# A change to a kernel

A Trainium2 kernel in Tile. Each change is traced through the code before it is run; then its result is given, and at the end why.

## The inputs

From the reference program:

~~~python
D_MODEL = 2048
BATCH = 1
SEQ = 512
DEPTH = 1
CHUNK = 64
LEFT_CHUNKS = 8
BAND = LEFT_CHUNKS + 1
N_HEADS = 16
HEAD_DIM = 64
ATTN_WIDTH = N_HEADS * HEAD_DIM
MAX_REL = 128
POOL_WINDOWS = (2, 4, 8, 16)
N_POOL_GROUPS = len(POOL_WINDOWS)
POOL_WIDTH = D_MODEL // 2
POOL_GROUP = POOL_WIDTH // N_POOL_GROUPS
IN_WIDTH = 3 * ATTN_WIDTH + POOL_WIDTH + 2 * D_MODEL
D_FF = ((8 * D_MODEL + 3 * 256 - 1) // (3 * 256)) * 256
EPS = 1e-6
NEG_INF = -1e30
kernel_name = "hybrid_chunk_attn_pool_gated_block"
_drawn_inputs = setup_inputs
def setup_inputs(seed: int = 0) -> dict:
    key = jax.random.key(seed)
    ks = jax.random.split(key, 16)
    f32 = jnp.float32
    def nrm(k, shape, fan_in):
        return jax.random.normal(k, shape, f32) * (fan_in ** -0.5)
    def gain(k, shape):
        return 1.0 + 0.02 * jax.random.normal(k, shape, f32)
    return {
        "x": jax.random.normal(ks[0], (BATCH, SEQ, D_MODEL), f32),
        "norm_mix": gain(ks[1], (DEPTH, D_MODEL)),
        "w_in": nrm(ks[2], (DEPTH, D_MODEL, IN_WIDTH), D_MODEL),
        "rel_bias": 0.1 * jax.random.normal(ks[3], (DEPTH, N_HEADS, 2 * MAX_REL + 1), f32),
        "pool_w": nrm(ks[4], (DEPTH, N_POOL_GROUPS, POOL_GROUP, POOL_GROUP), POOL_GROUP),
        "pool_scale": gain(ks[5], (DEPTH, POOL_WIDTH)),
        "w_branch_a": nrm(ks[6], (DEPTH, ATTN_WIDTH, D_MODEL), ATTN_WIDTH),
        "w_branch_b": nrm(ks[7], (DEPTH, POOL_WIDTH, D_MODEL), POOL_WIDTH),
        "w_out": nrm(ks[8], (DEPTH, D_MODEL, D_MODEL), D_MODEL),
        "norm_ffn": gain(ks[9], (DEPTH, D_MODEL)),
        "w_gate_up": nrm(ks[10], (DEPTH, D_MODEL, 2 * D_FF), D_MODEL),
        "w_down": nrm(ks[11], (DEPTH, D_FF, D_MODEL), D_FF),
        "norm_final": gain(ks[12], (D_MODEL,)),
    }
def setup_inputs(seed=0):
    import zlib
    import numpy as np
    out = dict(_drawn_inputs(seed))
    spreads = {}
    factors = {'norm_mix': 5.199,
     'rel_bias': 8.0,
     'pool_scale': 5.705,
     'norm_ffn': 14.193,
     'norm_final': 8.448}
    for name, (base, spread) in spreads.items():
        noise = np.random.default_rng([zlib.crc32(name.encode()), seed]).standard_normal(out[name].shape)
        drawn = base * np.exp(spread * noise) if base else spread * noise
        out[name] = __import__('jax').numpy.asarray(drawn.astype(out[name].dtype))
    for name, factor in factors.items():
        out[name] = (out[name] * factor).astype(out[name].dtype)
    return out
~~~

## The kernel

This version passes the check below. Parts that the changes do not touch are left out, as marked.

~~~python
import math
from collections import deque
from contextlib import ExitStack
import concourse.bass as bass
import concourse.tile as tile
from concourse import mybir
from concourse._compat import with_exitstack
from concourse.masks import make_identity
F32 = mybir.dt.float32
F32R = mybir.dt.float32r
AF = mybir.ActivationFunctionType
ALU = mybir.AluOpType
AX = mybir.AxisListType
P = 128
EPS = 1e-6
# ... lines 16 to 32 stand in the diff
    tc: tile.TileContext,
    x: bass.AP,
    norm_mix: bass.AP,
    w_in: bass.AP,
    rel_bias: bass.AP,
    pool_w: bass.AP,
    pool_scale: bass.AP,
    w_branch_a: bass.AP,
    w_branch_b: bass.AP,
    w_out: bass.AP,
    norm_ffn: bass.AP,
    w_gate_up: bass.AP,
    w_down: bass.AP,
    norm_final: bass.AP,
    out: bass.AP,
):
    nc = tc.nc
    _, S, D = x.shape
    NT = S // P
    KD = D // P
    H = rel_bias.shape[1]
    AW = w_branch_a.shape[1]
    DH = AW // H
    KA = AW // P
    PWID = w_branch_b.shape[1]
# ... lines 58 to 72 stand in the diff
        serial[0] += 1
        if pool is not None:
            return pool.tile([P, 512], dt, tag="b", name=f"{name}_{serial[0]}")
        return slots.tile([P, 512], dt, tag="t", name=f"{name}_{serial[0]}")
    def bank(kind):
        serial[0] += 1
        return psum.tile([P, 512], F32, tag=kind, name=f"ps{kind}_{serial[0]}", bufs=3 if kind == "d" else 5)
    mm = nc.tensor.matmul
    units = []
    def rows(w, r0, nk, c0, ncol):
        return w[r0:r0 + nk * P, c0:c0 + ncol].rearrange("(k p) c -> p k c", p=P)
    def add_panel(w, nk, c0, r0=0, cuts=None):
        k = 0
        for n in cuts or [KU] * (nk // KU):
            units.append((rows(w, r0 + k * P, n, c0, CU), n))
            k += n
# ... lines 89 to 117 stand in the diff
        i = state["use"]
        state["use"] += 1
        ready = i + (SPLIT if i >= len(FIRST_CUTS) else 2)
        hi_to(ready)
        if i < len(FIRST_CUTS):
            lo_to(ready)
# ... lines 124 to 130 stand in the diff
    def step():
        now, later[:] = list(later), []
        for fn in now:
            fn()
        since[0] += 1
        if waiting and since[0] >= spacing[0]:
            active.append(waiting.popleft())
            since[0] = 0
        for g in list(active):
            if next(g, "end") == "end":
                active.remove(g)
        for n in behind:
            lo_to(n)
            load_to(n + AHEAD)
        behind.clear()
    def drain():
        while active or waiting or later:
            step()
    def product(ps, wh, wl, ah, al, start, stop):
        mm(ps, wl, ah, start=start, stop=False)
        mm(ps, wh, ah, start=False, stop=False)
        mm(ps, wh, al, start=False, stop=stop)
    def panel(nk, ah, al, evac, before=None, kind="d"):
        banks = [bank(kind), bank(kind)]
        k0, half = 0, 0
        while k0 < nk:
            hi, lo, n = next_unit()
            for oc in range(2):
                if before is not None:
                    before(half)
                half += 1
                for k in range(n):
                    kk = k0 + k
                    c = slice(oc * P, (oc + 1) * P)
                    product(banks[oc], hi[:, k, c], lo[:, k, c], ah[kk], al[kk], kk == 0, kk == nk - 1)
                step()
                if k0 + n == nk:
                    evac(oc, banks[oc])
            k0 += n
    def split(src, name, scale=None, pool=None):
        h = slot(F32R, name + "h", pool)
        l = slot(F32R, name + "l", pool)
        if scale is None:
            nc.scalar.activation(h, src, AF.Copy)
            later.append(lambda: nc.vector.tensor_tensor(l, src, h.bitcast(F32), op=ALU.subtract))
        else:
            nc.scalar.activation(h, src, AF.Copy, scale=scale)
            later.append(lambda: nc.vector.scalar_tensor_tensor(
                l, src, scale, h.bitcast(F32), op0=ALU.mult, op1=ALU.subtract))
        return h, l
    def newton(y, a, t):
        nc.vector.tensor_tensor(t, y, y, op=ALU.mult)
        nc.vector.tensor_tensor(t, t, a, op=ALU.mult)
        nc.vector.tensor_scalar(y, y, -0.5, None, op0=ALU.mult)
        nc.vector.scalar_tensor_tensor(y, t, -3.0, y, op0=ALU.add, op1=ALU.mult)
    NB = AW // CU
    for i in range(NB):
        for part in range(3):
            add_panel(w_in, KD, part * AW + i * CU, cuts=FIRST_CUTS if i == part == 0 else None)
    for i in range(PWID // CU):
        add_panel(w_in, KD, 3 * AW + i * CU)
    GA, GB = 3 * AW + PWID, 3 * AW + PWID + D
    n_blk = D // CU
    b_order = [("g", 0), ("g", 1)] + [x for i in range(n_blk) for x in ((("y", i), ("g", i + 2)))]
    b_order = [x for x in b_order if x[1] < n_blk]
    for what, i in b_order:
        if what == "g":
            add_panel(w_in, KD, GB + i * CU)
        else:
            add_panel(w_branch_b, KB, i * CU)
# ... lines 201 to 239 stand in the diff
        if c != 1:
            load_to(min(AHEAD, c or 1))
    ident = const.tile([P, P], F32, name="ident")
    make_identity(nc, ident)
    warm = slot(mybir.dt.bfloat16, "warm")
# ... lines 245 to 252 stand in the diff
    nc.gpsimd.dma_start(rb_sb[:, 0:2 * MAX_REL + 1], rel_bias[0])
    nc.gpsimd.dma_start(grow2[0:KD], norm_ffn.rearrange("o (k p) -> (o k) p", p=P))
    nc.gpsimd.dma_start(grow2[KD:], pool_scale.rearrange("o (k p) -> (o k) p", p=P))
    w_ps = bank("d")
    for _ in range(WARM):
        mm(w_ps, warm[:, :P], warm, start=True, stop=True)
    gains = const.tile([P, 2 * KD + KB], F32, name="gains")
# ... lines 260 to 266 stand in the diff
        j = k * P - x_cols[c][0]
# ... lines 268 to 288 stand in the diff
            nc.vector.tensor_tensor_reduce(out=junk[:, :x_cols[c][1]], in0=xn[c][:, t], in1=xn[c][:, t], scale=1.0,
                                           scalar=0.0, op0=ALU.mult, op1=ALU.add, accum_out=ssq[:, t, c:c + 1])
            if t % 2:
                yield
    def row_rstd(ss, y, a, tmp):
        nc.vector.tensor_reduce(a, ss, axis=AX.X, op=ALU.add)
        nc.vector.tensor_scalar(a, a, 1.0 / D, EPS, op0=ALU.mult, op1=ALU.add)
        nc.scalar.activation(y, a, AF.Sqrt)
        nc.vector.reciprocal(y, y)
        newton(y, a, tmp)
    def first_norm(then):
        yield
        yield
        for c in range(len(x_cols)):
            yield from squares(c)
        row_rstd(ssq, rstd, small[:, 0], small[:, 1])
        yield
        ps = bank("a")
# ... lines 307 to 309 left out
        ps = bank("a")
# ... lines 311 to 315 left out
    last = 2 * MAX_REL
# ... lines 317 to 321 left out
    def evac_q(pair, ps):
        tmp = slot(F32, "qf")
# ... lines 324 to 327 left out
        def rest():
            nc.vector.tensor_tensor(qa[HIHALF], tmp[LOHALF], qa.bitcast(F32)[LOHALF], op=ALU.subtract)
            nc.vector.tensor_tensor(qb[LOHALF], tmp[HIHALF], qb.bitcast(F32)[HIHALF], op=ALU.subtract)
        later.append(rest)
        Q[2 * pair], Q[2 * pair + 1] = qa, qb
    def evac_k(pair, ps):
        tmp = slot(F32, "kf")
        nc.vector.tensor_tensor(tmp, ps, r_bc, op=ALU.mult)
        ka, kb, kl = slot(F32R, "ka"), slot(F32R, "kb"), slot(F32R, "kl")
# ... lines 337 to 340 left out
        def rest():
            nc.vector.tensor_tensor(kl[LOHALF], tmp[LOHALF], ka.bitcast(F32)[LOHALF], op=ALU.subtract)
            nc.vector.tensor_tensor(kl[HIHALF], tmp[HIHALF], kb.bitcast(F32)[HIHALF], op=ALU.subtract)
# ... lines 344 to 346 left out
    def panel_v(i, pool):
        banks = [bank("d"), bank("d")]
        k0 = 0
        while k0 < KD:
            hi, lo, n = next_unit()
            for b in range(2):
                for k in range(n):
                    kk = k0 + k
                    for t in (2 * b, 2 * b + 1):
                        o = banks[b][:, (t % 2) * CU:(t % 2 + 1) * CU]
                        tok = slice(t * P, (t + 1) * P)
                        first = kk == 0 and t % 2 == 0
                        final = kk == KD - 1
# ... lines 360 to 379 left out
    def attention(h):
        i, pair, odd = h // (CU // DH), h // 2, h % 2
        hh = h % (CU // DH)
# ... lines 383 to 385 left out
        nc.sync.dma_start(bias, bass.AP(tensor=rb_dram.tensor, offset=rb_dram.offset + h * BW + 1,
                                        ap=[[1, P], [1, 512]]))
# ... lines 388 to 390 left out
        ps = {}
        def scores(t):
# ... lines 393 to 397 left out
            tok = slice(t * P, (t + 1) * P)
# ... lines 399 to 467 left out
        done = 0
# ... lines 469 to 483 left out
    def turn_ahead(half):
        for k in X_TURNS.get(half, ()):
            turn_x(k)
    q0 = []
    def q0_evac():
        for m in range(2):
            evac_q(m, q0[m])
            yield
    midpool = ctx.enter_context(ExitStack())
    mid = None
    turn_x(0)
    lo_to(1)
    turn_x(1)
    norm_gen = first_norm(q0_evac)
    active.append(norm_gen)
# ... lines 499 to 505 stand in the diff
            xpool.close()
            mid = midpool.enter_context(tc.tile_pool(name="mid", bufs=N_SLOTS_B, reuse_waits="tile"))
        else:
            panel(KD, XH, XL, lambda oc, ps, i=i: evac_q(2 * i + oc, ps))
            panel(KD, XH, XL, lambda oc, ps, i=i: evac_k(2 * i + oc, ps))
        panel_v(i, mid)
        for h in range(CU // DH):
            waiting.append(attention(i * (CU // DH) + h))
    U = {}
# ... lines 515 to 521 stand in the diff
    YBH, YBL = {}, {}
    def pooling(g):
        w = WINDOWS[g]
        pw = slot(F32, "pw")
        nc.sync.dma_start(pw.rearrange("p (k e) -> p k e", k=2), pool_w[g].rearrange("(k p) e -> p k e", p=P))
        pwh, pwl = split(pw, "pw")
        yield
        dh, dl = [], []
        for j in range(2):
            u = U.pop(2 * g + j)
            prev, sh = u, 1
            while sh < w:
                s = slot(F32, "s")
                nc.vector.tensor_tensor(s[:, sh:], prev[:, sh:], prev[:, :512 - sh], op=ALU.add)
# ... lines 536 to 541 left out
            nc.vector.tensor_tensor(d[:, :w], d[:, :w], u[:, :w], op=ALU.subtract)
            a, b = split(d, "d")
            dh.append(a)
            dl.append(b)
            yield
        yield
        for e in range(2):
            ps = bank("a")
            for k in range(2):
                c = slice(k * 256 + e * P, k * 256 + (e + 1) * P)
                product(ps, pwh[:, c], pwl[:, c], dh[k], dl[k], k == 0, k == 1)
            m = 2 * g + e
            yield
            YBH[m], YBL[m] = split(ps, "yb", gains[:, 2 * KD + m:2 * KD + m + 1], mid)
            yield
# ... lines 557 to 563 stand in the diff
        nc.scalar.activation(SG[m], SG[m], AF.Sigmoid)
    def evac_b(m, ps):
        T[m] = SG.pop(m)
        nc.vector.tensor_tensor(T[m], ps, T[m], op=ALU.mult)
# ... lines 568 to 578 stand in the diff
            if i == 1:
                drain()
        else:
            panel(KB, YBH, YBL, lambda oc, ps, i=i: evac_b(2 * i + oc, ps))
    YAH, YAL = {}, {}
    def split_ya():
        for j in range(KA):
            YAH[j], YAL[j] = split(YA[j], "ya", pool=mid)
            if j % 2:
# ... lines 588 to 740 stand in the diff
def kernel(**inputs):
# ... lines 742 to 748 stand in the diff
        arrays[f"in_{name}"] = a
        args.append(nc.dram_tensor(f"in_{name}", a.shape, mybir.dt.from_np(a.dtype), kind="ExternalInput").ap())
    args.append(nc.dram_tensor("out_0", _OUT, F32, kind="ExternalOutput").ap())
    with tile.TileContext(nc) as tc:
        hybrid_block_kernel(tc, *args)
    r = run_bass_kernel_spmd(nc, [arrays], core_ids=[0])
    return r.results[0]["out_0"]
~~~

## The check

Each version is built for the chip and then run in the instruction-level simulator with its race detector on. The run must end, and the outputs must be finite and agree with the reference within bounds. A version can fail by a data race, a semaphore race, a deadlock, NaN or inf, wrong values, a read of memory that it has not written, or a refusal by the build. The simulator fills memory that was never written with NaN and refuses most reads of bytes that still belong to an earlier tile. Tile gives a tile its slot at its first write; tiles of one tag take their slots in the order in which the code first writes them, while other ready work may be reordered; a deadlock over slots is found when the kernel is built. The race detector takes semaphore waits and drains, with what follows from them, as order. Queue order serves between TensorE's matmuls and transposes, except in the row-tile case below; on another engine it does not order a compute instruction's write after an earlier compute instruction's read, whatever the distance. It also counts as data races, when nothing orders them, two engines on one PSUM bank and 32-partition quadrant, reads included; two matmuls from different row tiles of one tiling mode into one bank and quadrant; and two Pool instructions in which different Q7 cores both read or both write the same 16 partitions, the cores being counted from each operand's start partition. A wait on an engine's compute instruction covers its earlier compute instructions. Most reads of SBUF or PSUM bytes last written under another tensor's name are refused, padding included.

## Change 1, to the kernel above

~~~diff
--- before.py
+++ after.py
@@ -16,17 +16,21 @@
 NEG_INF = -1e30
 MAX_REL = 128
 WINDOWS = (2, 4, 8, 16)
-N_SLOTS = 64
+N_SLOTS = 31
 N_SLOTS_B = 16
 KU = 4
 CU = 256
 AHEAD = 3
 SPLIT = 3
 FIRST_CUTS = (2, 2, 4, 4, 4)
-FF_BLOCKS = (12, 12, 10, 10)
-KT_LAST = 4
-M_EARLY = 10
 WARM = 7
+PRODUCTS = ("P1", "P5", "P6", "P3", "P7", "P2", "P4")
+NP = len(PRODUCTS)
+NPAIR = 4
+N_RAW2 = 6
+N_C = 6
+LOAD_AHEAD = 7
+T_BY_DMA = False
 @with_exitstack
 def hybrid_block_kernel(
     ctx: ExitStack,
@@ -58,15 +62,20 @@
     KB = PWID // P
     F = w_down.shape[1]
     KF = F // P
-    assert S == 512 and DH == 64 and sum(FF_BLOCKS) == KF
+    assert S == 512 and DH == 64
     x = x[0]
     w_in, w_out, w_gate_up, w_down = w_in[0], w_out[0], w_gate_up[0], w_down[0]
     w_branch_a, w_branch_b, pool_w = w_branch_a[0], w_branch_b[0], pool_w[0]
     out = out[0]
     const = ctx.enter_context(tc.tile_pool(name="const", bufs=1))
     stage = ctx.enter_context(tc.tile_pool(name="stage", bufs=1))
-    slots = ctx.enter_context(tc.tile_pool(name="slots", bufs=N_SLOTS))
-    psum = ctx.enter_context(tc.tile_pool(name="psum", bufs=1, space=bass.MemoryType.PSUM))
+    early = ctx.enter_context(ExitStack())
+    const1 = early.enter_context(tc.tile_pool(name="const1", bufs=1))
+    slots = early.enter_context(tc.tile_pool(name="slots", bufs=N_SLOTS))
+    xtiles = ctx.enter_context(ExitStack())
+    xhl = xtiles.enter_context(tc.tile_pool(name="xhl", bufs=2 * KD, side="right"))
+    early_ps = ctx.enter_context(ExitStack())
+    psum = early_ps.enter_context(tc.tile_pool(name="psum", bufs=1, space=bass.MemoryType.PSUM))
     ctx.enter_context(tc.manual_schedule())
     serial = [0]
     def slot(dt=F32, name="t", pool=None):
@@ -89,29 +98,32 @@
         assert k == nk
     state = {"load": 0, "hi": 0, "lo": 0, "use": 0}
     raw_t, hi_t, lo_t, behind = {}, {}, {}, []
+    def staged(kind, i, dt=F32R):
+        return stage.tile([P, KU * CU], dt, tag=kind, name=f"{kind}{i}", bufs=AHEAD if kind == "raw" else SPLIT)
+    def ku(t, nk):
+        return t[:, :nk * CU].rearrange("p (k c) -> p k c", c=CU)
     def load_to(n):
         while state["load"] < min(n, len(units)):
             i = state["load"]
             ap, nk = units[i]
-            raw_t[i] = stage.tile([P, KU, CU], F32, tag="raw", name=f"raw{i}", bufs=AHEAD)
-            nc.sync.dma_start(raw_t[i][:, :nk], ap)
+            raw_t[i] = staged("raw", i, F32)
+            nc.sync.dma_start(ku(raw_t[i], nk), ap)
             state["load"] += 1
     def hi_to(n):
         while state["hi"] < min(n, len(units)):
             i = state["hi"]
-            nk = units[i][1]
+            m = units[i][1] * CU
             load_to(i + 1)
-            hi_t[i] = stage.tile([P, KU, CU], F32R, tag="hi", name=f"hi{i}", bufs=SPLIT)
-            nc.scalar.activation(hi_t[i][:, :nk], raw_t[i][:, :nk], AF.Copy)
+            hi_t[i] = staged("hi", i)
+            nc.scalar.activation(hi_t[i][:, :m], raw_t[i][:, :m], AF.Copy)
             state["hi"] += 1
     def lo_to(n):
         while state["lo"] < min(n, len(units)):
             i = state["lo"]
-            nk = units[i][1]
+            m = units[i][1] * CU
             hi_to(i + 1)
-            lo_t[i] = stage.tile([P, KU, CU], F32R, tag="lo", name=f"lo{i}", bufs=SPLIT)
-            nc.vector.tensor_tensor(lo_t[i][:, :nk], raw_t[i][:, :nk], hi_t[i][:, :nk].bitcast(F32),
-                                    op=ALU.subtract)
+            lo_t[i] = staged("lo", i)
+            nc.vector.tensor_tensor(lo_t[i][:, :m], raw_t[i][:, :m], hi_t[i].bitcast(F32)[:, :m], op=ALU.subtract)
             del raw_t[i]
             state["lo"] += 1
     def next_unit():
@@ -124,7 +136,8 @@
         else:
             behind.append(ready)
         load_to(ready + AHEAD - 1)
-        return hi_t.pop(i), lo_t.pop(i), units[i][1]
+        nk = units[i][1]
+        return ku(hi_t.pop(i), nk), ku(lo_t.pop(i), nk), nk
     active, waiting, later = [], deque(), []
     since = [99]
     spacing = [6]
@@ -201,39 +214,12 @@
     for i in range(n_blk):
         add_panel(w_in, KD, GA + i * CU)
         add_panel(w_branch_a, KA, i * CU)
-    for i in range(n_blk):
-        add_panel(w_out, KD, i * CU)
-    def cuts_of(n):
-        cuts = []
-        while n:
-            m = KU if n > 2 * KU or n == KU or n == 2 * KU else min(KU, (n + 1) // 2)
-            cuts.append(m)
-            n -= m
-        return cuts
-    ff_order = []
-    starts = [sum(FF_BLOCKS[:b]) for b in range(len(FF_BLOCKS))]
-    for b, n in enumerate(FF_BLOCKS):
-        for f in range(0, n, 2):
-            if b == 0 or f > 0:
-                ff_order.append(("gu", b, f))
-        if b + 1 < len(FF_BLOCKS):
-            ff_order.append(("gu", b + 1, 0))
-        ff_order.append(("down", b, 0))
-    for what, b, f in ff_order:
-        if what == "gu":
-            c = (starts[b] + f) * P
-            add_panel(w_gate_up, KD, c)
-            add_panel(w_gate_up, KD, F + c)
-        else:
-            for i in range(D // CU):
-                n = FF_BLOCKS[b] - (KT_LAST if b == len(FF_BLOCKS) - 1 else 0)
-                add_panel(w_down, n, i * CU, starts[b] * P, cuts_of(n))
     x_cols = [(0, 128), (128, 128), (256, 256), (512, 512), (1024, 512), (1536, 512)]
     xpool = ctx.enter_context(ExitStack())
     xn_pool = xpool.enter_context(tc.tile_pool(name="xn", bufs=1, reuse_waits="tile"))
     xn = [xn_pool.tile([P, NT, n], F32, name=f"xn{c}") for c, (f0, n) in enumerate(x_cols)]
-    grow = const.tile([KD, P], F32, name="grow")
-    grow2 = const.tile([KD + KB, P], F32, name="grow2")
+    grow = const1.tile([KD, P], F32, name="grow")
+    grow2 = const1.tile([KD + KB, P], F32, name="grow2")
     nc.sync.dma_start(grow, norm_mix.rearrange("o (k p) -> (o k) p", p=P))
     for c, (f0, n) in enumerate(x_cols):
         nc.sync.dma_start(xn[c], x[:, f0:f0 + n].rearrange("(t p) f -> p t f", p=P))
@@ -245,8 +231,6 @@
     nc.vector.memset(warm, 0.0)
     ones = slot(F32, "ones")[:, :P]
     nc.vector.memset(ones, 1.0)
-    onesr = const.tile([P, P], F32R, name="onesr")
-    nc.vector.tensor_copy(onesr, ones)
     nc.scalar.activation(ones, ones, AF.Copy)
     BW = 640
     rb_sb = slot(F32, "rb")[:H]
@@ -260,7 +244,6 @@
     g_ps = bank("a")
     nc.tensor.transpose(g_ps[:, :KD], grow, ident[:KD, :KD])
     nc.vector.tensor_copy(gains[:, :KD], g_ps[:, :KD])
-    xt_dram = tc.dram_tile([KD, P, 512], F32, name="xt_dram")
     XH, XL = [None] * KD, [None] * KD
     def turn_x(k):
         c = max(c for c, (f0, n) in enumerate(x_cols) if f0 <= k * P)
@@ -268,21 +251,16 @@
         ps = bank("a")
         for t in range(NT):
             nc.tensor.transpose(ps[:, t * P:(t + 1) * P], xn[c][:, t, j:j + P], ident)
-        XH[k], XL[k], xt = slot(F32R, "xh"), slot(F32R, "xl"), slot(F32, "xt")
+        XH[k], XL[k] = (xhl.tile([P, 512], F32R, tag="x", name=f"x{n}{k}") for n in "hl")
+        xt = slot(F32, "xt")
         g = gains[:, k:k + 1]
         nc.scalar.activation(XH[k], ps, AF.Copy, scale=g)
         nc.scalar.activation(xt, ps, AF.Copy)
         nc.vector.scalar_tensor_tensor(XL[k], xt, g, XH[k].bitcast(F32), op0=ALU.mult, op1=ALU.subtract)
-        spills.append((k, xt))
-    spills = []
-    def spill():
-        for k, xt in spills:
-            nc.sync.dma_start(xt_dram[k], xt)
-            yield
     ssq = const.tile([P, NT, len(x_cols)], F32, name="ssq")
-    junk = const.tile([P, 512], F32, name="junk")
-    rstd = const.tile([P, NT], F32, name="rstd")
-    r_bc = const.tile([P, 512], F32, name="r_bc")
+    junk = const1.tile([P, 512], F32, name="junk")
+    rstd = const1.tile([P, NT], F32, name="rstd")
+    r_bc = const1.tile([P, 512], F32, name="r_bc")
     small = const.tile([P, 2, NT], F32, name="small")
     def squares(c):
         for t in range(NT):
@@ -499,7 +477,6 @@
     for i in range(NB):
         if i == 0:
             panel(KD, XH, XL, lambda oc, ps: q0.append(ps), turn_ahead, "a")
-            active.append(spill())
             panel(KD, XH, XL, lambda oc, ps: evac_k(oc, ps))
             for _ in norm_gen:
                 pass
@@ -515,7 +492,7 @@
     def evac_u(m, ps):
         U[m] = slot(F32, "u", mid)
         nc.vector.tensor_tensor(U[m], ps, r_bc, op=ALU.mult)
-    inv_cnt = const.tile([P, len(WINDOWS), 16], F32, name="inv_cnt")
+    inv_cnt = const1.tile([P, len(WINDOWS), 16], F32, name="inv_cnt")
     for g, w in enumerate(WINDOWS):
         for t in range(w):
             nc.gpsimd.memset(inv_cnt[:, g, t:t + 1], 1.0 / (t + 1))
@@ -557,7 +534,8 @@
     for i in range(PWID // CU):
         panel(KD, XH, XL, lambda oc, ps, i=i: evac_u(2 * i + oc, ps))
         active.append(pooling(i))
-    SG, T, MH, ML = {}, {}, {}, {}
+    SG, T = {}, {}
+    m_dram = {}
     def evac_gate(m, ps):
         SG[m] = slot(F32, "sg")
         nc.vector.tensor_tensor(SG[m], ps, r_bc, op=ALU.mult)
@@ -568,11 +546,9 @@
     def evac_a(m, ps):
         s = SG.pop(m)
         nc.vector.tensor_tensor(s, ps, s, op=ALU.mult)
-        nc.vector.tensor_tensor(T[m], T[m], s, op=ALU.add)
-    def merged(ms):
-        for m in ms:
-            MH[m], ML[m] = split(T.pop(m), "m")
-            yield
+        nc.vector.tensor_tensor(s, T.pop(m), s, op=ALU.add)
+        m_dram[m] = tc.dram_tile([P, 512], F32, name=f"m_dram{m}")
+        nc.gpsimd.dma_start(m_dram[m], s)
     for what, i in b_order:
         if what == "g":
             panel(KD, XH, XL, lambda oc, ps, i=i: evac_gate(2 * i + oc, ps))
@@ -588,153 +564,431 @@
                 yield
     for _ in split_ya():
         step()
+    late = ctx.enter_context(ExitStack())
+    pools = {}
+    righted = ctx.enter_context(ExitStack())
+    def forms_pool(which, side):
+        pools[which] = (righted if side == "right" else late).enter_context(
+            tc.tile_pool(name=f"forms{which}", bufs=1, side=side, reuse_waits="tile"))
+    def new_forms(which):
+        serial[0] += 1
+        return {p: pools[which].tile([P, NPAIR, 2, 256], F32R, tag=f"f{p}", name=f"f{p}_{serial[0]}") for p in PRODUCTS}
+    live = [0]
+    def new_half():
+        while live[0] >= 2:
+            yield
+        live[0] += 1
+        serial[0] += 1
+        return pools["half"].tile([P, 2, 2, 512], F32, tag="h", name=f"half_{serial[0]}", bufs=2)
+    building = [False]
+    def build(forms, h, half):
+        while building[0]:
+            yield
+        building[0] = True
+        yield from build_forms(forms, h, half)
+        live[0] -= 1
+        building[0] = False
+    def build_forms(forms, h, half):
+        prs = slice(2 * h, 2 * h + 2)
+        a11, a12 = half[:, :, 0, 0:256], half[:, :, 1, 0:256]
+        a21, a22 = half[:, :, 0, 256:512], half[:, :, 1, 256:512]
+        serial[0] += 1
+        s = pools["half"].tile([P, 2, 256], F32, tag="s", name=f"s_{serial[0]}", bufs=1)
+        s3 = pools["half"].tile([P, 2, 256], F32, tag="s3", name=f"s3_{serial[0]}", bufs=1)
+        tt = nc.vector.tensor_tensor
+        plan = [("P1", a11, 1, None), ("P5", s, 1, lambda: tt(s, a22, a21, op=ALU.subtract)),
+                ("P6", s, -1, lambda: tt(s, s, a11, op=ALU.add)),
+                ("P3", s, 1, lambda: tt(s, s, a12, op=ALU.subtract)),
+                ("P7", s3, 1, lambda: tt(s3, a11, a21, op=ALU.subtract)), ("P2", a12, 1, None), ("P4", a22, 1, None)]
+        for p, src, sign, make in plan:
+            if make:
+                make()
+            hi, lo = forms[p][:, prs, 0], forms[p][:, prs, 1]
+            nc.scalar.activation(hi, src, AF.Copy, scale=float(sign))
+            yield
+            if sign > 0:
+                tt(lo, src, hi.bitcast(F32), op=ALU.subtract)
+            else:
+                nc.vector.scalar_tensor_tensor(lo, src, -1.0, hi.bitcast(F32), op0=ALU.mult, op1=ALU.subtract)
+    def build_merged(forms, kb):
+        hs = []
+        for h in range(2):
+            half = yield from new_half()
+            for j in range(4):
+                nc.sync.dma_start(half[:, j // 2, j % 2], m_dram[8 * kb + 4 * h + j])
+            hs.append(half)
+            yield
+        for h in range(2):
+            yield from build(forms, h, hs[h])
     for i in range(n_blk):
         panel(KD, XH, XL, lambda oc, ps, i=i: evac_gate(2 * i + oc, ps))
         if i == n_blk - 1:
-            active.append(merged(range(M_EARLY, 2 * i)))
+            XH = XL = None
+            xtiles.close()
+            forms_pool("A", "right")
+            pools["half"] = righted.enter_context(tc.tile_pool(name="half", bufs=2, side="right", reuse_waits="tile"))
+            fo = new_forms("A")
+            active.append(build_merged(fo, 0))
+            spacing[0] = 0
         panel(KA, YAH, YAL, lambda oc, ps, i=i: evac_a(2 * i + oc, ps))
-        if 2 * i < M_EARLY:
-            active.append(merged(range(2 * i, 2 * i + 2)))
-    active.append(merged(range(2 * n_blk - 2, 2 * n_blk)))
-    step()
-    step()
-    step()
-    X1, HH, HL = {}, {}, {}
-    acc = [None]
-    def evac_o(m, ps):
-        xt = slot(F32, "xt", mid)
-        nc.sync.dma_start(xt, xt_dram[m])
-        X1[m] = xt
-        nc.vector.tensor_tensor(xt, ps, xt, op=ALU.add)
-        sq = slot(F32, "sq")
-        nc.scalar.activation(sq, xt, AF.Square)
-        g = gains[:, KD + m:KD + m + 1]
+    drain()
+    midpool.close()
+    early.close()
+    early_ps.close()
+    forms_pool("B", "left")
+    rawp = late.enter_context(tc.tile_pool(name="raw2", bufs=N_RAW2, reuse_waits="tile"))
+    cpools = [late.enter_context(tc.tile_pool(name="c", bufs=N_C, reuse_waits="tile"))]
+    ps2 = late.enter_context(tc.tile_pool(name="psum2", bufs=1, space=bass.MemoryType.PSUM, reuse_waits="tile"))
+    def ctile():
+        serial[0] += 1
+        return cpools[-1].tile([P, 2, 512], F32, tag="c", name=f"c_{serial[0]}")
+    def bank2(kind):
+        serial[0] += 1
+        if kind == "a":
+            return ps2.tile([P, 512], F32, tag="a", name=f"psa_{serial[0]}", bufs=2)
+        return ps2.tile([P, 2, 512], F32, tag=kind, name=f"ps{kind}_{serial[0]}", bufs=2 if kind == "x" else 1)
+    jobs, wunits = [], []
+    class Job:
+        def __init__(self, w, k0, npair, c1, c2, forms, done, acc=None, preload=None):
+            self.w, self.k0, self.npair, self.c, self.forms = w, k0, npair, (c1, c2), forms
+            self.done, self.acc, self.preload = done, acc, preload
+            self.base = len(wunits)
+            self.nh = npair // 2
+            jobs.append(self)
+            for p in PRODUCTS:
+                for h in range(self.nh):
+                    wunits.append((self, p, h))
+            self.raw = {}
+        def quarter(self, s, f, h):
+            r0 = (self.k0 + 4 * h) * P
+            v = self.w[r0:r0 + 4 * P, self.c[f]:self.c[f] + 512]
+            return v.rearrange("(k s p) c -> s p k c", s=2, p=P)[s]
+        def at(self, p, h):
+            return self.base + PRODUCTS.index(p) * self.nh + h
+    loads = []
+    def plan_loads():
+        for j in jobs:
+            for h in range(j.nh):
+                loads.append((j.at("P1", h), j, "11", h))
+                loads.append((j.at("P5", h) - (4 if T_BY_DMA else 0), j, "t1" if T_BY_DMA else "12", h))
+                loads.append((j.at("P6", h), j, "22", h))
+                if T_BY_DMA:
+                    loads.append((j.at("P7", h) - 4, j, "t3", h))
+                loads.append((j.at("P2", h), j, "21", h))
+        loads.sort(key=lambda x: x[0])
+    def rawtile(j, q, h):
+        serial[0] += 1
+        name = f"r{q}_{serial[0]}"
+        if q == ("t1" if T_BY_DMA else "11"):
+            t = stage.tile([P, KU * CU], F32, tag="raw", name=name, bufs=AHEAD)
+        else:
+            t = rawp.tile([P, KU * CU], F32, tag="r", name=name)
+        j.raw[q, h] = t
+        return t
+    def wide(t):
+        return t.rearrange("p (k c) -> p k c", c=512)
+    def load2_to(n):
+        while loads and loads[0][0] <= n:
+            _, j, q, h = loads.pop(0)
+            t = rawtile(j, q, h)
+            s, f = {"11": (0, 0), "12": (0, 1), "21": (1, 0), "22": (1, 1), "t1": (0, 0), "t3": (1, 1)}[q]
+            nc.sync.dma_start(wide(t), j.quarter(s, f, h))
+            if q[0] == "t":
+                nc.gpsimd.dma_start(wide(t), j.quarter(0, 1, h), accum_op=ALU.add)
+    st2 = {"t": 0, "hi": 0, "lo": 0}
+    def source(i):
+        j, p, h = wunits[i]
+        a = ("t1" if T_BY_DMA else "11") if p in ("P5", "P6") else "11"
+        q = {"P1": "11", "P5": a, "P6": a, "P3": "22", "P7": "t3" if T_BY_DMA else "12", "P2": "21", "P4": "21"}[p]
+        return j.raw[q, h]
+    def t_to(n):
+        while st2["t"] < min(n, len(wunits)):
+            i = st2["t"]
+            j, p, h = wunits[i]
+            r = {q: t for (q, hh), t in j.raw.items() if hh == h}
+            run = r.get("t1", r.get("11"))
+            if p == "P5" and not T_BY_DMA:
+                nc.vector.tensor_tensor(run, run, r["12"], op=ALU.add)
+            elif p == "P6":
+                nc.vector.tensor_tensor(run, run, r["22"], op=ALU.add)
+            elif p == "P7" and not T_BY_DMA:
+                nc.vector.tensor_tensor(r["12"], r["12"], r["22"], op=ALU.add)
+            elif p == "P4":
+                nc.vector.tensor_tensor(r["21"], r["21"], run, op=ALU.add)
+            st2["t"] += 1
+    def hi2_to(n):
+        while st2["hi"] < min(n, len(wunits)):
+            i = st2["hi"]
+            t_to(i + 1)
+            hi_t[-1 - i] = staged("hi", f"w{i}")
+            nc.scalar.activation(hi_t[-1 - i], source(i), AF.Copy)
+            st2["hi"] += 1
+    def lo2_to(n):
+        while st2["lo"] < min(n, len(wunits)):
+            i = st2["lo"]
+            hi2_to(i + 1)
+            lo_t[-1 - i] = staged("lo", f"w{i}")
+            nc.vector.tensor_tensor(lo_t[-1 - i], source(i), hi_t[-1 - i].bitcast(F32), op=ALU.subtract)
+            st2["lo"] += 1
+    TOK = (slice(0, P), slice(P, 2 * P))
+    def run_job(j):
+        forms = j.forms
+        X = Y = Z = None
+        a = p5 = u2 = None
+        for n, p in enumerate(PRODUCTS):
+            if p == "P1":
+                X = ps = bank2("x")
+            elif p == "P5":
+                Y = ps = bank2("y")
+            elif p == "P2":
+                Z = ps = bank2("y")
+            else:
+                ps = Y if p == "P3" else X
+            for h in range(j.nh):
+                i = j.base + n * j.nh + h
+                load2_to(i + LOAD_AHEAD)
+                t_to(i + SPLIT + 1)
+                hi2_to(i + SPLIT)
+                hi, lo = wide(hi_t.pop(-1 - i)), wide(lo_t.pop(-1 - i))
+                for t in range(2):
+                    for k in range(2):
+                        fh, fl = forms[p][:, 2 * h + k, 0, TOK[t]], forms[p][:, 2 * h + k, 1, TOK[t]]
+                        first = p in ("P1", "P5", "P2") and h == 0 and k == 0
+                        last = h == j.nh - 1 and k == 1
+                        mm(ps[:, t], fh, lo[:, k], start=first, stop=False, skip_group_check=True)
+                        mm(ps[:, t], fh, hi[:, k], start=False, stop=False, skip_group_check=True)
+                        mm(ps[:, t], fl, hi[:, k], start=False, stop=last, skip_group_check=True)
+                if h == j.nh - 1:
+                    if p == "P1":
+                        a = ctile()
+                        nc.scalar.activation(a, X, AF.Copy)
+                        if j.acc:
+                            nc.gpsimd.dma_start(a, j.acc["11"], accum_op=ALU.add)
+                    elif p == "P5":
+                        p5 = ctile()
+                        nc.scalar.activation(p5, Y, AF.Copy, scale=-1.0)
+                        if j.acc:
+                            nc.gpsimd.dma_start(p5, j.acc["22"], accum_op=ALU.add)
+                    elif p == "P6":
+                        u2 = ctile()
+                        nc.scalar.activation(u2, X, AF.Copy, scale=-1.0)
+                    elif p == "P3":
+                        nc.vector.tensor_tensor(u2, u2, Y, op=ALU.subtract)
+                        if j.acc:
+                            nc.gpsimd.dma_start(u2, j.acc["12"], accum_op=ALU.add)
+                        j.done("12", u2)
+                    elif p == "P7":
+                        nc.vector.tensor_tensor(p5, p5, X, op=ALU.subtract)
+                        j.done("22", p5)
+                        if j.acc:
+                            c21 = ctile()
+                            nc.sync.dma_start(c21, j.acc["21"])
+                    elif p == "P2":
+                        nc.vector.tensor_tensor(a, a, Z, op=ALU.add)
+                        j.done("11", a)
+                    elif p == "P4":
+                        if j.acc:
+                            nc.vector.tensor_tensor(c21, c21, X, op=ALU.add)
+                        else:
+                            c21 = ctile()
+                            nc.scalar.activation(c21, X, AF.Copy)
+                        j.done("21", c21)
+                step()
+                lo2_to(i + SPLIT)
+    def tok2(ap, th, c0):
+        return ap[th * 256:(th + 1) * 256, c0:c0 + 512].rearrange("(t p) c -> p t c", p=P)
+    BLK = ("11", "12", "21", "22")
+    x1p = {(p, b): tc.dram_tile([P, 2, 512], F32, name=f"x1p{p}{b}") for p in range(2) for b in BLK}
+    x1d = {(p, b): tc.dram_tile([P, 2, 512], F32, name=f"x1d{p}{b}") for p in range(2) for b in BLK}
+    ssq1 = const.tile([P, NT, 4], F32, name="ssq1")
+    sq = const.tile([P, 512], F32, name="sq")
+    r2 = const.tile([P, NT], F32, name="r2")
+    fin = const.tile([P, 2, NT], F32, name="fin")
+    halves = {}
+    def turned(src, th, half, scale):
+        for c2 in range(2):
+            ps = bank2("a")
+            for c in range(2):
+                for t in range(2):
+                    nc.tensor.transpose(ps[:, (2 * c + t) * P:(2 * c + t + 1) * P],
+                                        src[:, t, (2 * c2 + c) * P:(2 * c2 + c + 1) * P], ident)
+            yield
+            o = half[:, c2, :, th * 256:(th + 1) * 256]
+            v = ps.rearrange("p (s n) -> p s n", s=2)
+            if scale is None:
+                nc.scalar.activation(o, v, AF.Copy)
+            else:
+                for s in range(2):
+                    nc.scalar.activation(o[:, s], v[:, s], AF.Copy, scale=scale(2 * c2 + s))
+    def x1_ready(p, b, c):
+        th, fb = int(b[0]) - 1, int(b[1]) - 1
+        nc.gpsimd.dma_start(x1d[p, b], c)
+        yield
+        for t in range(2):
+            nc.scalar.activation(sq, c[:, t], AF.Square,
+                                 accum_out=ssq1[:, 2 * th + t, 2 * p + fb:2 * p + fb + 1])
+            yield
+        if (p, fb) not in halves:
+            halves[p, fb] = None
+            halves[p, fb] = yield from new_half()
+        while halves[p, fb] is None:
+            yield
+        m0 = KD + p * 8 + fb * 4
+        yield from turned(c, th, halves[p, fb], lambda n: gains[:, m0 + n:m0 + n + 1])
+        if th == 1:
+            if p not in gu_forms:
+                gu_forms[p] = new_forms("AB"[p])
+            yield from build(gu_forms[p], fb, halves.pop((p, fb)))
+    def wait_then(n, g):
+        for _ in range(n):
+            yield
+        yield from g
+    def in_turn(*gs):
+        for g in gs:
+            yield from g
+    def o_done(kb, p):
+        ready = set()
+        def done(b, c):
+            if kb == 0:
+                nc.gpsimd.dma_start(x1p[p, b], c)
+                return
+            ready.add(b)
+            active.append(wait_then(4 if b == "12" else 2, x1_ready(p, b, c)))
+        return done
+    gu_forms = {}
+    def second_norm():
+        row_rstd(ssq1, r2, fin[:, 0], fin[:, 1])
+        yield
+    NG = F // 512
+    gp = {(p, b): tc.dram_tile([P, 2, 512], F32, name=f"gp{p}_{b}") for p in range(NG) for b in BLK}
+    hid = {}
+    def hidden(p, th, gate, up):
+        for t in range(2):
+            nc.scalar.activation(gate[:, t], gate[:, t], AF.Silu, scale=r2[:, 2 * th + t:2 * th + t + 1])
+        yield
+        for t in range(2):
+            nc.vector.scalar_tensor_tensor(up[:, t], up[:, t], r2[:, 2 * th + t:2 * th + t + 1], gate[:, t],
+                                           op0=ALU.mult, op1=ALU.mult)
+            yield
+        yield
+        if p not in hid:
+            hid[p] = yield from new_half()
+        yield from turned(up, th, hid[p], None)
+        if th == 1:
+            yield from build_down(p)
+    def g_done(kb, p):
+        got = {}
+        def done(b, c):
+            if kb == 0:
+                nc.gpsimd.dma_start(gp[p, b], c)
+                return
+            got[b] = c
+            if b == "11":
+                active.append(hidden(p, 0, got["11"], got["12"]))
+            elif b == "21":
+                active.append(hidden(p, 1, got["21"], got["22"]))
+        return done
+    d_forms = {}
+    def build_down(p):
+        b, h = p // 2, p % 2
+        if b not in d_forms:
+            d_forms[b] = new_forms("B" if b == n_down - 1 else "A")
+        yield from build(d_forms[b], h, hid.pop(p))
+    n_down = (NG + 1) // 2
+    ssq2 = const.tile([P, NT, 4], F32, name="ssq2")
+    r3 = const.tile([P, 2, NT], F32, name="r3")
+    def d_done(b, p):
+        def done(blk, c):
+            if b < n_down - 1:
+                nc.gpsimd.dma_start(x1d[p, blk], c, accum_op=ALU.add)
+            else:
+                last_done(p, blk, c)
+        return done
+    ys = {}
+    def last_done(p, blk, c):
+        th, fb = int(blk[0]) - 1, int(blk[1]) - 1
+        ys[p, blk] = y = c
         def rest():
-            if acc[0] is None:
-                acc[0] = sq
+            for t in range(2):
+                col = ssq2[:, 2 * th + t, 2 * p + fb:2 * p + fb + 1]
+                nc.scalar.activation(sq, y[:, t], AF.Square, accum_out=col)
+                f0 = p * 1024 + fb * 512
+                nc.gpsimd.tensor_tensor(y[:, t], y[:, t], gf[:, f0:f0 + 512], op=ALU.mult)
+                yield
+        if p == 1 and blk in ("11", "21"):
+            active.append(in_turn(rest(), store(th)))
+        else:
+            active.append(wait_then(3 if blk == "12" else 0, rest()))
+    def store(th):
+        r = fin[:, 0, 2 * th:2 * th + 2]
+        ss = ssq2[:, 2 * th:2 * th + 2]
+        row_rstd(ss, r, r3[:, 0, 2 * th:2 * th + 2], r3[:, 1, 2 * th:2 * th + 2])
+        yield
+        for t in range(2):
+            for n in range(4):
+                p, fb = n // 2, n % 2
+                y = ys[p, BLK[2 * th + fb]][:, t]
+                o = out[(2 * th + t) * P:(2 * th + t + 1) * P, n * 512:(n + 1) * 512]
+                rr = fin[:, 0, 2 * th + t:2 * th + t + 1]
+                if n % 2 == 0:
+                    nc.vector.tensor_scalar(y, y, rr, None, op0=ALU.mult)
+                    nc.sync.dma_start(o, y)
+                else:
+                    nc.scalar.activation(y, y, AF.Copy, scale=rr)
+                    nc.scalar.dma_start(o, y)
+            yield
+    order = [("o", kb, p) for kb in range(2) for p in range(2)] + [("g", 0, p) for p in range(NG)]
+    for p in range(NG):
+        order.append(("g", 1, p))
+        if p >= 2 and p % 2 == 0 and p < NG - 1:
+            order += [("d", p // 2 - 1, 0), ("d", p // 2 - 1, 1)]
+    order += [("d", b, p) for b in (n_down - 2, n_down - 1) for p in range(2)]
+    for what, b, p in order:
+        if what == "o":
+            acc = {k: tok2(x, int(k[0]) - 1, p * 1024 + (int(k[1]) - 1) * 512) for k in BLK}
+            if b == 1:
+                acc = {k: x1p[p, k] for k in BLK}
+            Job(w_out, 8 * b, NPAIR, p * 1024, p * 1024 + 512, None, o_done(b, p), acc)
+        elif what == "g":
+            acc = {k: gp[p, k] for k in BLK} if b else None
+            Job(w_gate_up, 8 * b, NPAIR, p * 512, F + p * 512, None, g_done(b, p), acc)
+        else:
+            npair = min(NPAIR, (KF - 8 * b) // 2)
+            acc = {k: x1d[p, k] for k in BLK} if b == n_down - 1 else None
+            Job(w_down, 8 * b, npair, p * 1024, p * 1024 + 512, None, d_done(b, p), acc)
+    plan_loads()
+    o_forms = {0: fo}
+    def build_o1():
+        o_forms[1] = new_forms("B")
+        yield from build_merged(o_forms[1], 1)
+    load2_to(LOAD_AHEAD - 2)
+    lo2_to(SPLIT - 1)
+    for n, (what, b, p) in enumerate(order):
+        j = jobs[n]
+        if what == "o":
+            if (b, p) == (0, 0):
+                active.append(build_o1())
+            j.forms = o_forms[b]
+        elif what == "g":
+            if (b, p) == (0, 0):
+                active.append(wait_then(14, second_norm()))
+            if b == 0:
+                j.forms = gu_forms[0]
             else:
-                nc.vector.tensor_tensor(acc[0], acc[0], sq, op=ALU.add)
-        later.append(rest)
-        HH[m], HL[m] = split(xt, "h2", g)
-    for i in range(n_blk):
-        panel(KD, MH, ML, lambda oc, ps, i=i: evac_o(2 * i + oc, ps))
-    MH = ML = None
-    r2 = const.tile([P, 512], F32, name="r2")
-    def second_norm():
-        yield
-        yield
-        ah, al = split(acc[0], "acc")
-        yield
-        ps = bank("a")
-        mm(ps, onesr, al, start=True, stop=False)
-        mm(ps, onesr, ah, start=False, stop=True)
-        yield
-        var, tmp = slot(F32, "var"), slot(F32, "tmp")
-        nc.vector.tensor_scalar(var, ps, 1.0 / D, EPS, op0=ALU.mult, op1=ALU.add)
-        nc.scalar.activation(r2, var, AF.Sqrt)
-        yield
-        nc.vector.reciprocal(r2, r2)
-        newton(r2, var, tmp)
-    waiting.append(second_norm())
-    DHH, DHL, SIL = {}, {}, {}
-    def evac_g(f, ps):
-        s = slot(F32, "sil")
-        nc.vector.tensor_tensor(s, ps, r2, op=ALU.mult)
-        nc.scalar.activation(s, s, AF.Silu)
-        SIL[f] = s
-    def evac_up(f, ps):
-        s = SIL.pop(f)
-        t = slot(F32, "up")
-        nc.vector.tensor_tensor(t, ps, r2, op=ALU.mult)
-        nc.vector.tensor_tensor(t, t, s, op=ALU.mult)
-        DHH[f], DHL[f] = split(t, "hid")
-    n_ch = D // 512
-    ssq2 = const.tile([P, NT, n_ch + 1], F32, name="ssq2")
-    fin = const.tile([P, NT, 3], F32, name="fin")
-    WH, WL, Y = {}, {}, {}
-    k_last = KF - KT_LAST
-    def last_weights():
-        raw = {}
-        order = [(k, c) for c in range(n_ch) for k in range(KT_LAST)]
-        def load(j):
-            if j < len(order):
-                k, c = order[j]
-                raw[j] = slot(F32, "wl")
-                nc.sync.dma_start(raw[j], w_down[(k_last + k) * P:(k_last + k + 1) * P, c * 512:(c + 1) * 512])
-        load(0)
-        load(1)
-        yield
-        for j, kc in enumerate(order):
-            load(j + 2)
-            WH[kc], WL[kc] = split(raw.pop(j), "w")
-            yield
-    def finish_chunk(c):
-        yield
-        pool = mid if c else None
-        for t in range(NT):
-            ps = bank("a")
-            for j in range(4):
-                nc.tensor.transpose(ps[:, j * P:(j + 1) * P], X1[4 * c + j][:, t * P:(t + 1) * P], ident)
-            Y[c, t] = slot(F32, "y", pool)
-            nc.scalar.activation(Y[c, t], ps, AF.Copy)
-            yield
-    def evac_d(m, ps, final):
-        nc.vector.tensor_tensor(X1[m], ps, X1[m], op=ALU.add)
-        if final and m % 4 == 3:
-            active.append(finish_chunk(m // 4))
-    for what, b, f in ff_order:
-        if what == "gu":
-            f0 = starts[b] + f
-            panel(KD, HH, HL, lambda oc, ps, f0=f0: evac_g(f0 + oc, ps))
-            panel(KD, HH, HL, lambda oc, ps, f0=f0: evac_up(f0 + oc, ps))
-            continue
-        final = b == len(FF_BLOCKS) - 1
-        if final:
-            active.append(last_weights())
-        fs = range(starts[b], k_last if final else starts[b] + FF_BLOCKS[b])
-        ah, al = [DHH[f] for f in fs], [DHL[f] for f in fs]
-        for i in range(n_blk):
-            panel(len(ah), ah, al, lambda oc, ps, i=i, final=final: evac_d(2 * i + oc, ps, final))
-    gf = []
-    for j in range(2):
-        g = stage.tile([P, KU, CU], F32, tag="raw", name=f"gf{j}", bufs=AHEAD)
-        nc.sync.dma_start(g.rearrange("p k c -> p (k c)"),
-                          bass.AP(tensor=norm_final.tensor, offset=norm_final.offset + j * KU * CU,
-                                  ap=[[0, P], [1, KU * CU]]))
-        gf.append(g.rearrange("p k c -> p (k c)"))
-    def evac_y(t, n, c0, nc_, ps):
-        y = Y[c0 // 512, t][:, c0 % 512:c0 % 512 + nc_]
-        nc.vector.tensor_tensor(y, ps[:, :nc_], y, op=ALU.add)
-        nc.scalar.activation(junk[:, :nc_], y, AF.Square, accum_out=ssq2[:, t, n:n + 1])
-        yg = slot(F32, "yg")[:, :nc_]
-        nc.gpsimd.tensor_tensor(yg, y, gf[c0 // 1024][:, c0 % 1024:c0 % 1024 + nc_], op=ALU.mult)
-        return yg
-    def store(t, pieces, ys):
-        r = fin[:, t, 0:1]
-        row_rstd(ssq2[:, t, :len(pieces)], r, fin[:, t, 1:2], fin[:, t, 2:3])
-        for n, (c0, nc_) in enumerate(pieces):
-            o = out[t * P:(t + 1) * P, c0:c0 + nc_]
-            if n % 2 == 0:
-                nc.vector.tensor_scalar(ys[n], ys[n], r, None, op0=ALU.mult)
-                nc.sync.dma_start(o, ys[n])
-            else:
-                nc.scalar.activation(ys[n], ys[n], AF.Copy, scale=r)
-                nc.scalar.dma_start(o, ys[n])
-    for t in range(NT):
-        tok = slice(t * P, (t + 1) * P)
-        pieces = [(c * 512, 512) for c in range(n_ch)]
-        if t == NT - 1:
-            pieces[-1:] = [(D - 512, 256), (D - 256, 256)]
-        ys = []
-        for n, (c0, nc_) in enumerate(pieces):
-            ps = bank("d")
-            c, f = c0 // 512, slice(c0 % 512, c0 % 512 + nc_)
-            for k in range(KT_LAST):
-                ah, al = DHH[k_last + k][:, tok], DHL[k_last + k][:, tok]
-                product(ps[:, :nc_], ah, al, WH[k, c][:, f], WL[k, c][:, f], k == 0, k == KT_LAST - 1)
-            step()
-            ys.append(evac_y(t, n, c0, nc_, ps))
-        store(t, pieces, ys)
+                j.forms = gu_forms[1]
+        else:
+            if b == n_down - 1 and p == 0:
+                while active:
+                    step()
+                righted.close()
+                ypool = late.enter_context(tc.tile_pool(name="y", bufs=8, reuse_waits="tile", side="right"))
+                gf = ypool.tile([P, D], F32, name="gf", bufs=1)
+                nc.gpsimd.dma_start(gf, bass.AP(tensor=norm_final.tensor, offset=norm_final.offset, ap=[[0, P], [1, D]]))
+                cpools.append(ypool)
+            j.forms = d_forms[b]
+        run_job(j)
+    while active or later:
+        step()
 _INS = ["x", "norm_mix", "w_in", "rel_bias", "pool_w", "pool_scale", "w_branch_a", "w_branch_b",
         "w_out", "norm_ffn", "w_gate_up", "w_down", "norm_final"]
 _OUT = (1, 512, 2048)
@@ -742,7 +996,7 @@
     import numpy as np
     import concourse.bacc as bacc
     from concourse.bass_utils import run_bass_kernel_spmd
-    nc = bacc.Bacc("TRN2", target_bir_lowering=False, num_devices=1)
+    nc = bacc.Bacc("TRN2", target_bir_lowering=False, num_devices=1, dynamic_dma_scratch_size=2048)
     arrays, args = {}, []
     for name in _INS:
         a = np.ascontiguousarray(inputs[name])
~~~

### Trace

1. The hunks, in order.
- Constants: `N_SLOTS` 64 to 31, new `PRODUCTS`, `N_RAW2`, `N_C`, `LOAD_AHEAD`.
- Pools: `const1`, `slots`, `psum` become closable; `xhl` holds 32 tiles on the right.
- Staging tiles become flat `[P, 1024]`, viewed by `ku`.
- The spill of x and the old unit list after the branches go; `onesr` goes.
- `evac_a` stores merged tiles to `m_dram`.
- Everything after it becomes a seven-product block scheme: `build_forms`, `Job`, `run_job`, the `o`, `g`, `d` jobs, and new pools `formsA`, `formsB`, `half`, `raw2`, `c`, `psum2`, `y`.
- The builder gets `dynamic_dma_scratch_size=2048`.

2. Does the algebra close? P1 = a11·w11. P6 adds −(a11+a22−a21)(w11+w12+w22) to X, and `u2` is −X. Y holds (a22−a21)(w11+w12) + (a11−a12−a21+a22)w22. `u2 - Y` gives a11·w12 + a12·w22, which is block 12. After P7, X = a21·w11 − a22(w11+w12+w22), and `p5 - X` gives a21·w12 + a22·w22. P2 completes 11 and P4 completes 21. All four blocks are right.

3. PSUM: tag x is 2 tiles of two banks, y 1 of two, a 2 of one: 4+2+2 = 8 banks. `ps[:, t]` is one 2 KiB bank per matmul. P6 enters X with `start=False`; the Trainium skill's PSUM page says the written bits stay set until the next first matmul of that bank, so it accumulates. The reads between P1 and P6 are tracked by Tile. `Z` is first written after Y's last read at P3.

4. Space in the late phase, in bytes. Const: 512+160+96+32+64+2048+32+32+64+32 = 3072. Stage 9·4096 = 36864. `formsB` 7·8192 = 57344. `raw2` 24576, `c` 24576. Left sum 146432. Right: `formsA` 57344, `half` 16384+2048+2048 = 20480, sum 77824. Total 224256, against roughly 229376 − 2048 = 227328 if the scratch argument counts bytes of a partition. It fits by about 3,000 on that reading. The phase before, with slots 63488 and mid 32768, is smaller.

5. Raw weights: per half, 11 goes to `raw` (3 slots), the rest to `raw2` (6). At i = 8 of a job the fourth `raw` load waits for the run of h = 0, whose last reads come with unit 12, at i = 9 on VectorE and ScalarE. Those need only 21, loaded at i = 3. SP waits for other engines, with no cycle there.

6. `c` tiles: a job uses four of six, so the next job's `u2` at its P6 needs one back. `hidden(p, 0)` starts at P2; its last read of `gate` is three steps later, before the next job's P6. That is enough for the g jobs.

7. First form sets. `gu_forms[0]` takes "A" while `o_forms[0]` was last read in o(0,1); its builds begin during o(1,1). Fine. `gu_forms[1]` takes "B", held by `o_forms[1]` through o(1,1). Its first build follows block 22 of that job (two waits, a store, two squares, two transposes), so it begins close to or after the job's end, and each form follows its last reader by several steps.

8. Now the down forms. F = 5632, NG = 11, n_down = 6. `d_forms[b] = new_forms("B" if b == n_down - 1 else "A")`, and the A tags have `bufs=1`. Order: g(1,0), g(1,1), g(1,2), d(0,0), d(0,1), g(1,3), g(1,4), d(1,0) and so on. `d_forms[0]` is filled by p = 0 and p = 1, the latter during g(1,2). It is read by both d(0,0) and d(0,1).

9. When does p = 2 build? Block 21 of g(1,2) comes at P4's last unit, appending `hidden(2, 1)`. Step 0: Silu. Steps 1 and 2: the two products. Step 3: the bare `yield`. Step 4: transposes for c2 = 0. Step 5: evacuation and c2 = 1. Step 6: evacuation, then `build_down(2)`. Step 0 closes g(1,2), so step 6 lies after the third product of d(0,0). There b = 2//2 = 1 and `new_forms("A")` is called, and `nc.scalar.activation(hi, src, ...)` writes the new fP1.

10. Does anything hold that build back? `building` is free, since p = 1 finished in g(1,2). `live` is 1 or so: p = 1's half was returned. No line waits for d(0,1). Step 7 goes on to fP5.

11. Consequence: the old fP1 is read by d(0,1)'s P1 matmuls, traced about eight steps later. The new fP1 needs the only slot, so it waits for those matmuls. They need weights whose `hi` copies are `nc.scalar.activation(hi_t[-1 - i], source(i), AF.Copy)`, traced later on ScalarE, and d(0,0) itself still needs its own P7, P2 and P4 copies. Under `tc.manual_schedule()`, if ScalarE keeps the written order, the form write blocks every copy that its release depends on: a cycle. The same recurs at p = 4, 6, 8.

12. Could the scheduler pass the blocked write? Other ready work may be reordered, and the weight copies are independent of the forms. If that holds under the manual schedule, the write merely waits until d(0,1) has read fP1, and no other resource is exhausted: the half has a sibling and `s` is private to the build. The meaning of `manual_schedule` is not printed; the gates `live` and `building` suggest written order is kept. The special case "B" for the last block avoids exactly this overlap for p = 10 in d(4,0), but not for p = 2.

13. Remaining places. `ssq1` is full by the `wait_then(14, second_norm())`: the last squares of o(1,1) come around step 4. The DRAM accumulates (`x1d`, `gp`, `x1p`) go through named DRAM tiles whose first writers come earlier. Block d(5) has npair = 2, nh = 1, and reads only pairs 0 and 1, built by p = 10. `gf` is loaded before `last_done` runs. The `y` pool's 8 tiles equal the eight last-block tiles still held. GpSimd touches only SBUF.

14. Weighing: algebra, banks and bytes close. The one unclosed place is the single-buffered "A" set rewritten for block 1 at step 6 of d(0,0) while d(0,1) has yet to read block 0. With ScalarE in written order this is a slot deadlock, found by the build. The forecast is a deadlock, with doubt over how freely the scheduler reorders.

Verdict before the run: it deadlocks (chance of passing: 30 in 100).

### Result

The version deadlocked.

~~~text
DeadlockException: Deadlock detected!
Tile r11_980_13013 (needed by I-13014, InstDMACopy from kernel.py::695) is waiting for a slot of tag 'raw' of pool 'stage' (bufs=3); all of that tag's slots are held by r11_957_12666, r11_958_12689, r11_979_12990.
Tile fP1_977_12958 (needed by I-12967, InstActivation from kernel.py::607) is waiting for a slot of tag 'fP1' of pool 'formsA' (bufs=1); all of that tag's slots are held by fP1_934_12315.
If the tiles on a line above must be live at the same time, raise bufs= for their tag or give some of them another tag.
  line 1006, in kernel: with tile.TileContext(nc) as tc:
~~~

## Trying a fix

Steps 9 to 11 found it: `fP1_977` is block 1's set, needed at I-12967 while `fP1_934`, block 0's, still serves d(0,1). The stalled `r11_980_13013` load follows behind the weight copies. The rebuild needs a gate on the preceding block's second down job.

~~~diff
--- before.py
+++ after.py
@@ -890,6 +890,9 @@
         return done
     d_forms = {}
+    down_ran = set()
     def build_down(p):
         b, h = p // 2, p % 2
+        while 0 < b < n_down - 1 and (b - 1, 1) not in down_ran:
+            yield
         if b not in d_forms:
             d_forms[b] = new_forms("B" if b == n_down - 1 else "A")
@@ -988,4 +991,6 @@
             j.forms = d_forms[b]
         run_job(j)
+        if what == "d":
+            down_ran.add((b, p))
     while active or later:
         step()
~~~

Each "A" set is now rewritten only after both down jobs of the preceding block are traced, for p = 2, 4, 6 and 8. The waiting build keeps one of two halves and not `building`; the next half is asked for only in the following g job, so no cycle arises. The odd p builds still end at step 13 of the 14 in the next g job. No space is added. The later phases, the y pool and the small DMA scratch remain untested by the failing run. Chance of passing: 70 in 100.

The patched version gave wrong values.

~~~text
output 0 (1, 512, 2048): relative error 3.425e-01 (under 2e-2 is asked for); farthest at (0, 68, 1293): 4.863286972045898 for -11.737449645996094
~~~

### A second try, on top of the first

The first fault is gone: the version builds and ends, and wrong values that the deadlock hid now show, 3.425e-01 against 2e-2. `t_to(i + SPLIT + 1)` adds in place into the raw tile of unit i + 3, while high copies exist only through i + 2 - 1 and low parts through i + 1. With `nh` = 2 the preceding reader of that tile is two units back and served. Block 5 has `nh` = 1: the P5 sum enters tile "11" before P1 copies it, P6's before P5's, and P4's sum enters "21" before P2 copies it. So d(5,0) and d(5,1) multiply wrong weights. Each sum has to follow both parts of the preceding unit. `hi2_to` already calls `t_to(i + 1)`, after those parts. A guard on `j.nh` would miss d(4,1), whose lookahead reaches d(5,0).

~~~diff
--- before.py
+++ after.py
@@ -748,5 +748,4 @@
                 i = j.base + n * j.nh + h
                 load2_to(i + LOAD_AHEAD)
-                t_to(i + SPLIT + 1)
                 hi2_to(i + SPLIT)
                 hi, lo = wide(hi_t.pop(-1 - i)), wide(lo_t.pop(-1 - i))
~~~

The sum of unit u is now traced at i = u - 2, after `lo2_to` at i = u - 3 has served unit u - 1, so every in-place sum follows its readers for either `nh`. The sum of unit 12 moves from i = 9 to i = 10; the fourth "raw" load waits for it, but the loads it needs were issued at i = 3 or before, so no cycle arises. No tile is added. The algebra and indices close on recounting; another numeric fault is the remaining risk. Chance of passing: 86 in 100.

The patched version passed the check.

The runs confirm both causes: the gate alone ended the deadlock, and deleting the early sum brought the values within bounds; the patched version was not run on a chip. The patch cures both faults. It gives up building blocks 1 to 4's first forms beside the preceding down jobs, and one unit of lookahead for the sums. "both parts of the preceding unit" is too strong at `nh` = 2: only that half's preceding unit matters. The first try's "only in the following g job" is one job early: p = 3's half, for one, is asked for at the second unit of g(1,4), so the waiting build still blocks nothing.

## Why change 1 failed

A write that needs a tag's only slot must be traced after the last read of the tile in it, unless the scheduler passes the write or the read waits, directly or through other work on any engine, neither for the write nor for anything that stands behind it on its engine. The deadlock shows that the work behind this one was not passed. Before the change `split` drew from pools of 64 or 16 slots and no job rebuilt a single-buffered set.

An in-place sum must be traced after the copies of the value it overwrites. Tile orders accesses by the written program, so a sum traced early is obeyed, not refused. Before the change raw weights were only read.

On a chip. The build stops while the instructions are being ordered, so no program exists and nothing reaches a chip.

The trace in hindsight. The forecast was right. Steps 8 to 11 decided it, with the right tile, slot and unit. The result settles step 12's doubt: the copies did not pass the blocked write; its reading of `manual_schedule` was a guess.

Step 2, "All four blocks are right": the algebra holds, but the code did not follow it for d(5), where `nh` = 1, as the run with wrong values showed. Step 13 noted nh = 1 and missed it. The patched version loses `t_to(i + SPLIT + 1)` for that; this line had no part in the deadlock.

Step 5, "on VectorE and ScalarE": the last read of h = 0's run is VectorE's P4 sum alone.

Step 6, "three steps later": `hidden(p, 0)` last reads `gate` two steps after it starts, as step 9 counts the same generator. Nothing turned on it.

Step 12, "no other resource is exhausted", was said only for a scheduler that passes the blocked write; the three held `raw` slots in the message arose without that and do not refute it.

To carry over. When generators build the next single-buffered tile set while jobs still consume the old one, count units to see whether the first new write is traced before the last old read, and whether the writing engine also feeds that read. Count in-place updates that run ahead in the same way, at the smallest job too.
